# A change to a kernel

A Trainium2 kernel in Tile for eight cores. Each change is traced through the code before it is run; then its result is given, and at the end why.

## The reference

~~~python
import math
import jax, jax.numpy as jnp
from jax import lax
import numpy as np
D_MODEL = 1024
BATCH = 1
SEQ = 2048
DEPTH = 1
MIX_WIDTH = D_MODEL
ATT_WIDTH = MIX_WIDTH // 2
POOL_WIDTH = MIX_WIDTH - ATT_WIDTH
HEAD_DIM = 64
N_Q_HEADS = ATT_WIDTH // HEAD_DIM
N_KV_HEADS = 2
Q_PER_KV = N_Q_HEADS // N_KV_HEADS
KV_WIDTH = N_KV_HEADS * HEAD_DIM
Q_BLOCK = 128
GRID_W = 64
AXIS_ROPE_DIM = HEAD_DIM // 2
ROPE_THETA = 10000.0
POOL_WINDOWS = (2, 4, 8, 16)
N_POOL_GROUPS = len(POOL_WINDOWS)
POOL_GROUP_DIM = POOL_WIDTH // N_POOL_GROUPS
IN_PROJ_WIDTH = ATT_WIDTH + 2 * KV_WIDTH + POOL_WIDTH
D_FF = 2816
CONV_W = 3
N_MOD = 6
EPS = 1e-6
kernel_name = "hybrid_gqa_pool_convffn_adaln_block"
def rmsnorm(x, g):
    xf = x.astype(jnp.float32)
    y = xf * lax.rsqrt(jnp.mean(xf * xf, axis=-1, keepdims=True) + EPS)
    return (y * g.astype(jnp.float32)).astype(x.dtype)
def axial_rope_tables(T):
    rows = T // GRID_W
    row = jnp.repeat(jnp.arange(rows), GRID_W).astype(jnp.float32)
    col = jnp.tile(jnp.arange(GRID_W), rows).astype(jnp.float32)
    inv = 1.0 / (ROPE_THETA ** (jnp.arange(0, AXIS_ROPE_DIM, 2, dtype=jnp.float32) / AXIS_ROPE_DIM))
    ang_r = row[:, None] * inv[None, :]
    ang_c = col[:, None] * inv[None, :]
    return jnp.cos(ang_r), jnp.sin(ang_r), jnp.cos(ang_c), jnp.sin(ang_c)
def rotate_chunk(u, cos, sin):
    half = AXIS_ROPE_DIM // 2
    u1, u2 = u[..., :half], u[..., half:]
    cos = cos[None, :, None, :]
    sin = sin[None, :, None, :]
    return jnp.concatenate([u1 * cos - u2 * sin, u2 * cos + u1 * sin], axis=-1)
def apply_axial_rope(u, tables):
    cr, sr, cc, sc = tables
    uf = u.astype(jnp.float32)
    out = jnp.concatenate([rotate_chunk(uf[..., :AXIS_ROPE_DIM], cr, sr),
                           rotate_chunk(uf[..., AXIS_ROPE_DIM:], cc, sc)], axis=-1)
    return out.astype(u.dtype)
def blocked_gqa(q, k, v):
    B, T = q.shape[0], q.shape[1]
    nb = T // Q_BLOCK
    q = q * jnp.asarray(1.0 / math.sqrt(HEAD_DIM), q.dtype)
    qb = q.reshape(B, nb, Q_BLOCK, N_KV_HEADS, Q_PER_KV, HEAD_DIM).transpose(1, 0, 2, 3, 4, 5)
    def one_block(qblk):
        s = jnp.einsum('bqkgd,bskd->bkgqs', qblk, k).astype(jnp.float32)
        p = jax.nn.softmax(s, axis=-1).astype(v.dtype)
        return jnp.einsum('bkgqs,bskd->bqkgd', p, v)
    o = lax.map(one_block, qb)
    return o.transpose(1, 0, 2, 3, 4, 5).reshape(B, T, N_Q_HEADS * HEAD_DIM)
def centred_mean_minus_self(u, w):
    B, T, C = u.shape
    uf = u.astype(jnp.float32)
    S = jnp.concatenate([jnp.zeros((B, 1, C), jnp.float32), jnp.cumsum(uf, axis=1)], axis=1)
    t = jnp.arange(T)
    lo = jnp.maximum(t - w // 2, 0)
    hi = jnp.minimum(t + w // 2 - 1, T - 1)
    win = S[:, hi + 1] - S[:, lo]
    cnt = (hi - lo + 1).astype(jnp.float32)[None, :, None]
    return (win / cnt - uf).astype(u.dtype)
def pool_mixer(u, w_pool, pool_scale):
    B, T, _ = u.shape
    ug = u.reshape(B, T, N_POOL_GROUPS, POOL_GROUP_DIM)
    pooled = jnp.stack([centred_mean_minus_self(ug[:, :, g], POOL_WINDOWS[g])
                        for g in range(N_POOL_GROUPS)], axis=2)
    mixed = jnp.einsum('btgc,gcd->btgd', pooled, w_pool)
    return mixed.reshape(B, T, POOL_WIDTH) * pool_scale
def conv_gated_ffn(h, w_up, conv_w, conv_b, w_down):
    u = h @ w_up
    up = jnp.pad(u, ((0, 0), (1, 1), (0, 0)))
    u = up[:, :-2] * conv_w[0] + up[:, 1:-1] * conv_w[1] + up[:, 2:] * conv_w[2] + conv_b
    gate, val = u[..., :D_FF], u[..., D_FF:]
    return (jax.nn.silu(gate) * val) @ w_down
def setup_float32(seed: int = 0) -> dict:
    key = jax.random.key(0)
    ks = jax.random.split(key, 16)
    f32 = jnp.float32
    nrm = lambda k, shape, s: jax.random.normal(k, shape, f32) * s
    return {
        "x": nrm(ks[0], (BATCH, SEQ, D_MODEL), 1.0),
        "c": nrm(ks[1], (BATCH, D_MODEL), 1.0),
        "w_ada": nrm(ks[2], (DEPTH, D_MODEL, N_MOD * D_MODEL), 0.5 * D_MODEL ** -0.5),
        "b_ada": nrm(ks[3], (DEPTH, N_MOD * D_MODEL), 0.01),
        "norm1_g": 1.0 + nrm(ks[4], (DEPTH, D_MODEL), 0.02),
        "w_in": nrm(ks[5], (DEPTH, D_MODEL, IN_PROJ_WIDTH), D_MODEL ** -0.5),
        "q_norm_g": 1.0 + nrm(ks[6], (DEPTH, HEAD_DIM), 0.02),
        "k_norm_g": 1.0 + nrm(ks[7], (DEPTH, HEAD_DIM), 0.02),
        "w_pool": nrm(ks[8], (DEPTH, N_POOL_GROUPS, POOL_GROUP_DIM, POOL_GROUP_DIM), POOL_GROUP_DIM ** -0.5),
        "pool_scale": 1.0 + nrm(ks[9], (DEPTH, POOL_WIDTH), 0.1),
        "w_out": nrm(ks[10], (DEPTH, MIX_WIDTH, D_MODEL), MIX_WIDTH ** -0.5),
        "norm2_g": 1.0 + nrm(ks[11], (DEPTH, D_MODEL), 0.02),
        "w_up": nrm(ks[12], (DEPTH, D_MODEL, 2 * D_FF), D_MODEL ** -0.5),
        "conv_w": nrm(ks[13], (DEPTH, CONV_W, 2 * D_FF), CONV_W ** -0.5),
        "conv_b": nrm(ks[14], (DEPTH, 2 * D_FF), 0.01),
        "w_down": nrm(ks[15], (DEPTH, D_FF, D_MODEL), D_FF ** -0.5),
    }
def reference_float32(x, c, w_ada, b_ada, norm1_g, w_in, q_norm_g, k_norm_g, w_pool, pool_scale,
              w_out, norm2_g, w_up, conv_w, conv_b, w_down):
    B, T, D = x.shape
    tables = axial_rope_tables(T)
    c_act = jax.nn.silu(c)
    for l in range(DEPTH):
        mod = c_act @ w_ada[l] + b_ada[l]
        sh1, sc1, g1, sh2, sc2, g2 = [m[:, None, :] for m in jnp.split(mod, N_MOD, axis=-1)]
        h = rmsnorm(x, norm1_g[l]) * (1.0 + sc1) + sh1
        proj = h @ w_in[l]
        o0 = ATT_WIDTH
        o1 = o0 + KV_WIDTH
        o2 = o1 + KV_WIDTH
        q = proj[..., :o0].reshape(B, T, N_Q_HEADS, HEAD_DIM)
        k = proj[..., o0:o1].reshape(B, T, N_KV_HEADS, HEAD_DIM)
        v = proj[..., o1:o2].reshape(B, T, N_KV_HEADS, HEAD_DIM)
        u_pool = proj[..., o2:]
        q = apply_axial_rope(rmsnorm(q, q_norm_g[l]), tables)
        k = apply_axial_rope(rmsnorm(k, k_norm_g[l]), tables)
        att = blocked_gqa(q, k, v)
        pool = pool_mixer(u_pool, w_pool[l], pool_scale[l])
        mix = jnp.concatenate([att, pool], axis=-1) @ w_out[l]
        x = x + g1 * mix
        h2 = rmsnorm(x, norm2_g[l]) * (1.0 + sc2) + sh2
        x = x + g2 * conv_gated_ffn(h2, w_up[l], conv_w[l], conv_b[l], w_down[l])
    return x
_drawn_inputs = setup_float32
def setup_float32(seed=0):
    import zlib
    import numpy as np
    out = dict(_drawn_inputs(seed))
    spreads = {}
    factors = {'b_ada': 5.252,
     'norm1_g': 8.0,
     'q_norm_g': 8.0,
     'k_norm_g': 8.0,
     'pool_scale': 2.97,
     'norm2_g': 8.0,
     'conv_b': 34.441}
    for name, (base, spread) in spreads.items():
        noise = np.random.default_rng([zlib.crc32(name.encode()), seed]).standard_normal(out[name].shape)
        drawn = base * np.exp(spread * noise) if base else spread * noise
        out[name] = __import__('jax').numpy.asarray(drawn.astype(out[name].dtype))
    for name, factor in factors.items():
        out[name] = (out[name] * factor).astype(out[name].dtype)
    return out
def setup_inputs():
    return {k: jnp.asarray(v).astype(jnp.bfloat16) for k, v in setup_float32(0).items()}
def reference(**inputs):
    out = reference_float32(**{k: v.astype(jnp.float32) for k, v in inputs.items()})
    return jax.tree.map(lambda v: v.astype(jnp.bfloat16), out)
~~~

## The kernel

This version passes the check below. Parts that the changes do not touch are left out, as marked.

~~~python
import numpy as np
import concourse.bass as bass
from concourse import mybir
from concourse.libnrt import PhysicalAddress, get_dma_mask_from_physical, logical_to_physical_core_id
F32 = mybir.dt.float32
BF = mybir.dt.bfloat16
FH = mybir.dt.float16
ACT = mybir.ActivationFunctionType
ALU = mybir.AluOpType
AX = mybir.AxisListType
NC = 8
T = 2048
D = 1024
TL = T // NC
KC = D // 128
DFF = 2816
MF = DFF // 128
EPS = 1e-6
GRP = [list(range(NC))]
WINS = (2, 4, 8, 16)
MA = 16
WARM = 18
MSC = 128.0
MSC2 = float(np.array([MSC, MSC], np.float16).view(np.float32)[0])
def input_shard_spec():
    sh = ("core_a", "core_b", "hbm")
    return {"c": (None, sh), "w_ada": (None, sh, None)}
ORDER = list(range(0, 64)) + list(range(192, 256)) + list(range(64, 192))
# ... lines 29 to 57 left out
def kernel(tc, ins, outs):
# ... lines 59 to 65 left out
    def after(inst, prev):
        tc.add_manual_dep(inst.ins, prev.ins.name, sync_dep, reason="order of loads")
        return inst
    with (
        tc.sbuf_pool(name="c", bufs=1) as cp,
        tc.sbuf_pool(name="xw", bufs=1, reuse_waits="tile") as xp,
        tc.sbuf_pool(name="uw", bufs=1, reuse_waits="tile") as up_,
    ):
        pid = nc.sync.partition_id()
# ... lines 75 to 79 left out
        ep = ep_cm.__enter__()
        def banks(tag, n, bufs):
            return lambda name=tag, dt=F32: pp.tile([128, n * (512 if dt == F32 else 1024)], dt, name=name, tag=tag, bufs=bufs)
        psA, psB, psV, psT = banks("a", 2, 2), banks("b", 1, 2), banks("v", 1, 1), banks("t", 1, 1)
        mk = ep.tile([128, TL], FH, name="mk")
        mva = ep.tile([128, 2, 2, 65], BF, name="mva")
        KA = xp.tile([128, NC, 2, TL], FH, name="KA", offset=32768)
        VA = ep.tile([128, NC, 260], BF, name="VA")
        qA = [ep.tile([128, 4, 2, 128], FH, name=f"qA{t}") for t in range(2)]
        zt = [ep.tile([128, 128], FH, name=f"z{i}") for i in range(2)]
        hx = cp.tile([128, 10, 16], BF, name="hx")
        mhalf = cp.tile([128, 8], F32, name="mhalf")
        def constants():
            nc.vector.memset(mhalf[:], -0.5)
            nc.vector.memset(mva[:], 1.0)
            for t in range(2):
                nc.vector.memset(qA[t][64:128, :, 0, :], 0.0)
                nc.vector.memset(qA[t][0:64, :, 1, :], 0.0)
                nc.vector.memset(zt[t][:], 0.0)
                nc.vector.memset(hx[:, 9 * t, :], 0.0)
        x = ins["x"]
        one = cp.tile([128, 1], F32, name="one")
        nc.vector.memset(one[:], 1.0)
        warm = cp.tile([128, 1], F32, name="warm")
        nc.scalar.activation(warm[:], one[:], ACT.Exp)
        constants()
        c_sb = cp.tile([128, 1], BF, name="c_sb")
        nc.sync.dma_start(out=c_sb[:], in_=ins["c"][:, :].rearrange("o p -> p o"))
        wa = xp.tile([128, 6 * D], BF, name="wa", offset=0)
        nc.sync.dma_start(out=wa[:, 0 : 2 * D], in_=ins["w_ada"][0, :, 0 : 2 * D])
        xt = [cp.tile([128, D], BF, name=f"xt{i}") for i in range(2)]
        xh = cp.tile([16, D], BF, name="xh")
        tab = cp.tile([128, 384], F32, name="tab")
        base = nc.sync.snap(pid * TL)
        nc.sync.dma_start(out=xt[0][0:64, :], in_=x[0, bass.ds(base, 64), :])
        nc.sync.dma_start(out=xt[0][64:128, :], in_=x[0, bass.ds(base + 192, 64), :])
        nc.sync.dma_start(out=xt[1][:, :], in_=x[0, bass.ds(base + 64, 128), :])
        nc.scalar.dma_start(out=tab[:], in_=tab_d[bass.ds(nc.scalar.snap(pid_a * 128), 128), :])
        hl = nc.scalar.snap((pid_a * TL + (T - 8)) % T)
# ... lines 119 to 123 left out
        r1 = cp.tile([68, 128], BF, name="r1")
        r2 = cp.tile([128, 128], BF, name="r2")
        r3 = cp.tile([48, 128], BF, name="r3")
        gqk = cp.tile([128, 2, 64], BF, name="gqk")
        cwr = ins["conv_w"][0].flatten().rearrange("(a b) -> a b", b=128)
        rows = lambda a: a.rearrange("(a b) -> a b", b=128)
        nc.gpsimd.dma_start(out=r1[0:48, :], in_=rows(ins["b_ada"][0, :]))
        nc.gpsimd.dma_start(out=r1[48:56, :], in_=rows(ins["norm1_g"][0, :]))
        nc.gpsimd.dma_start(out=r1[56:64, :], in_=rows(ins["norm2_g"][0, :]))
        nc.gpsimd.dma_start(out=r1[64:68, :], in_=rows(ins["pool_scale"][0, :]))
        nc.gpsimd.dma_start(out=gqk[:, 1, :], in_=ins["k_norm_g"][0:1, :].to_broadcast([128, 64]))
        nc.gpsimd.dma_start(out=gqk[:, 0, :], in_=ins["q_norm_g"][0:1, :].to_broadcast([128, 64]))
        wi = xp.tile([128, KC, 1280], BF, name="wi", offset=12288)
        wiv = ins["w_in"][0].rearrange("(k p) n -> p k n", p=128)
        nc.sync.dma_start(out=wi[:, :, 512:768], in_=wiv[:, :, 512:768])
        ce = cp.tile([128, 1], F32, name="ce")
        nc.scalar.activation(ce[:], c_sb[:], ACT.Exp, scale=-1.0)
        nc.vector.tensor_scalar(ce[:], ce[:], 1e38, 1.0, ALU.min, ALU.add)
        cr = cp.tile([128, 1], F32, name="cr")
        nc.vector.reciprocal(cr[:], ce[:])
        ca = cp.tile([128, 1], FH, name="ca")
# ... lines 145 to 147 left out
        idh = cp.tile([128, 128], FH, name="idh")
        nc.vector.tensor_copy(idh[:], idf)
        idb = cp.tile([128, 128], BF, name="idb")
        nc.vector.tensor_copy(idb[:], idf)
        sel = cp.tile([8, 8, 128], FH, name="sel")
        nc.gpsimd.tensor_copy(sel[:], idf[0:8, 0:8].unsqueeze(2).to_broadcast([8, 8, 128]))
        mods = cp.tile([128, 48], F32, name="mods")
        ptl = cp.tile([128, 48], F32, name="ptl")
        pta = [cp.tile([128, NC, 16], F32, name="pta0"), cp.tile([128, NC, 32], F32, name="pta1")]
        def ada_mm(i):
            lo, hi = ((0, 16), (16, 48))[i]
            ps = psV("ada")
            for t in range(lo, hi):
                nc.tensor.matmul(ps[:, t : t + 1], lhsT=wa[:, t * 128 : (t + 1) * 128], rhs=ca[:], start=True, stop=True)
            (nc.vector.tensor_copy if i == 0 else nc.scalar.copy)(ptl[:, lo:hi], ps[:, lo:hi])
        def ada_ag(i):
            lo, hi = ((0, 16), (16, 48))[i]
            with tc.collective(replica_groups=GRP, shared_outs=[pta[i][:]], sems=1) as cc:
                inc = cc.remote_dma_broadcast_einops(pta[i][:], ptl[:, lo:hi], remote_sem=cc.sems[0], repeat="R p f -> S p R f")
                trig = cc.last_trigger
                cc.wait_inc(cc.sems[0], inc, acquire=[pta[i][:]])
            return trig
        def ada_sum(i):
            lo, hi = ((0, 16), (16, 48))[i]
            nc.vector.tensor_reduce(mods[:, lo:hi], pta[i][:].rearrange("p r t -> p t r"), AX.X, ALU.add)
            nc.vector.tensor_add(mods[:, lo:hi], mods[:, lo:hi], cols[:, lo:hi])
        cols = cp.tile([128, 68], F32, name="cols")
        cwc = cp.tile([128, 176], F32, name="cwc")
        pst = psT("rt", BF)
        nc.tensor.transpose(pst[:, 0:68], r1[:, :], idb[0:68, 0:68])
        nc.vector.tensor_copy(cols[:], pst[:, 0:68])
        ada_mm(0)
        wps = psA("warm")
        for i in range(WARM):
            nc.tensor.matmul(wps[:, 0:256], lhsT=wa[:, 0:128], rhs=wa[:, 0:256], start=True, stop=True)
        trig = ada_ag(0)
        ada_sum(0)
        for o in (0, 256):
            after(nc.sync.dma_start(out=wi[:, :, o : o + 256], in_=wiv[:, :, o : o + 256]), trig)
        after(nc.sync.dma_start(out=wa[:, 2 * D : 6 * D], in_=ins["w_ada"][0, :, 2 * D : 6 * D]), trig)
        for o in (768, 1024):
            after(nc.sync.dma_start(out=wi[:, :, o : o + 256], in_=wiv[:, :, o : o + 256]), trig)
        band = up_.tile([128, 2, 4, TL], FH, name="band", offset=57344)
        bandh = up_.tile([16, 4, TL], FH, name="bandh", offset=61440)
        after(nc.sync.dma_start(out=band[:], in_=band_d[bass.ds(nc.sync.snap(pid * 128), 128), :].rearrange("p (t g q) -> p t g q", t=2, g=4)), trig)
        after(nc.sync.dma_start(out=bandh[:], in_=bandh_d[bass.ds(nc.sync.snap(pid * 16), 16), :].rearrange("p (g q) -> p g q", g=4)), trig)
        wpl = cp.tile([128, 4, 128], BF, name="wpl")
        after(nc.sync.dma_start(out=wpl[:], in_=ins["w_pool"][0].rearrange("g c d -> c g d")), trig)
        n1, n2 = cols[:, 48:56], cols[:, 56:64]
        psc, cvb = cols[:, 64:68], cwc[:, 132:176]
        a1 = cp.tile([128, 8], F32, name="a1")
        nc.vector.scalar_tensor_tensor(a1[:], mods[:, 8:16], 1.0, n1, ALU.add, ALU.mult)
        b1 = mods[:, 0:8]
        if True:
            def rstd_of(ms, name, w=1, parts=128):
                r = ep.tile([128, w], F32, name=name)
                nc.vector.tensor_scalar(r[0:parts], ms, EPS, None, ALU.add)
                nc.gpsimd.tensor_tensor(r[0:parts], r[0:parts], mhalf[0:parts, 0:w], ALU.pow)
                return r
            hT = up_.tile([128, KC, 272], FH, name="hT", offset=49152)
            psx = [psB(f"xT{i}", FH)[:].rearrange("p (k c) -> p k c", k=4) for i in range(2)]
            psh = psV("xTh", FH)
            xn0 = None
            for i, (xx, p) in enumerate(((xt[0], 128), (xt[1], 128), (xh, 16))):
                ms = ep.tile([128, 1], F32, name=f"ms{i}")
                sq = ep.tile([128, D], BF, name="sq", bufs=1, tag="sq")
                nc.scalar.activation(sq[0:p], xx[0:p, :], ACT.Square, scale=1.0 / 32, accum_out=ms[0:p])
                r = rstd_of(ms[0:p], f"n1_{i}", 1, p)
                xn = ep.tile([128, D], FH, name="xn", bufs=2 if i < 2 else 1, tag="xn" if i < 2 else "xnh")
                nc.vector.tensor_scalar(xn[0:p], xx[0:p, :], r[0:p], None, ALU.mult)
                xn0 = xn if i == 0 else xn0
                for k in range(KC):
                    o = psx[k // 4][:, k % 4, i * 128 : (i + 1) * 128] if i < 2 else psh[:, k * 128 : k * 128 + p]
                    nc.tensor.transpose(o, xn[0:p, k * 128 : (k + 1) * 128], idh[0:p, 0:p])
            hraw = ep.tile([128, KC, 16], F32, name="hraw")
            nc.vector.tensor_copy(hraw[:], psh[:].rearrange("p (k c) -> p k c", k=KC)[:, :, 0:16])
            wps = psA("warm")
            for i in range(12):
                nc.tensor.matmul(wps[:, 0:256], lhsT=idh[:], rhs=xn0[:, 0:256], start=True, stop=True)
            rg = cp.tile([128, 2, 2, 2, 64], F32, name="rg")
            gf = cp.tile([128, 2, 64], F32, name="gf")
            nc.gpsimd.tensor_copy(gf[:, 1, :], gqk[:, 1, :])
            nc.gpsimd.tensor_scalar(gf[:, 0, :], gqk[:, 0, :], 0.125, 0.0, ALU.mult, ALU.add)
            for z in (1, 0):
                for t in range(2):
                    nc.gpsimd.tensor_mul(rg[:, t, z, 0, :], rope[:, t, 0:64], gf[:, z, :])
                    sv = rope[:, t, 64:128].rearrange("p (a b i) -> p a b i", a=2, b=2)
                    gv = gf[:, z, :].rearrange("p (a b i) -> p a b i", a=2, b=2)
                    ov = rg[:, t, z, 1, :].rearrange("p (a b i) -> p a b i", a=2, b=2)
                    for b in range(2):
                        nc.gpsimd.tensor_mul(ov[:, :, b, :], sv[:, :, b, :], gv[:, :, 1 - b, :])
            def rope_of(ps, nh, t, z, t1, t2, eng=nc.vector):
                pv = ps.rearrange("p (h d) -> p h d", d=64)
# ... lines 241 to 251 left out
            def mean_sq(ps, nh, name):
                sq = ep.tile([128, 512], F32, name="rsq", bufs=1, tag="rsq")
                nc.scalar.activation(sq[:, 0 : nh * 64], ps, ACT.Square, scale=0.125)
                ss = ep.tile([128, nh], F32, name=name)
                nc.vector.tensor_reduce(ss[:], sq[:, 0 : nh * 64].rearrange("p (h d) -> p h d", d=64), AX.X, ALU.add)
                return rstd_of(ss[:], name + "r", nh)
            qp = [ep.tile([128, 512], FH, name=f"qp{t}") for t in range(2)]
            kr = ep.tile([128, 2, 128], FH, name="kr")
            kt1 = ep.tile([128, 2, 128], F32, name="kt1")
            kt2 = ep.tile([128, 2, 128], F32, name="kt2")
            ksq = ep.tile([128, 2, 128], F32, name="ksq")
            kss = ep.tile([128, 4], F32, name="kss")
            def q_mm(t, ps, ks):
                for k in ks:
                    nc.tensor.matmul(ps, lhsT=hT[:, k, t * 128 : (t + 1) * 128], rhs=wi[:, k, 0:512], start=k == 0, stop=k == KC - 1)
            def q_rope(t, ps):
                r = mean_sq(ps, 8, f"q{t}")
                t1 = ep.tile([128, 512], F32, name="rt1", bufs=1, tag="rt1")
                t2 = ep.tile([128, 512], F32, name="rt2", bufs=1, tag="rt2")
                rope_of(ps, 8, t, 0, t1[:], t2[:])
                nc.vector.tensor_mul(
                    qp[t][:].rearrange("p (j g d) -> p j g d", g=2, d=64), t1[:].rearrange("p (g j d) -> p j g d", g=2, d=64),
                    r[:].rearrange("p (g j) -> p j g", g=2).unsqueeze(3).to_broadcast([128, 4, 2, 64]),
                )
            def q_rope_pool(t, ps):
                q = ep.tile([128, 512], F32, name="q_sb")
                nc.scalar.copy(q[:], ps)
                r = mean_sq(q[:], 8, f"q{t}")
                t1 = ep.tile([128, 512], F32, name="rt1", bufs=1, tag="rt1")
                t2 = ep.tile([128, 512], F32, name="rt2", bufs=1, tag="rt2")
                rope_of(q[:], 8, t, 0, t1[:], t2[:], nc.gpsimd)
                nc.gpsimd.tensor_mul(
                    qp[t][:].rearrange("p (j g d) -> p j g d", g=2, d=64), t1[:].rearrange("p (g j d) -> p j g d", g=2, d=64),
                    r[:].rearrange("p (g j) -> p j g", g=2).unsqueeze(3).to_broadcast([128, 4, 2, 64]),
                )
            def q_T(t):
                pt = psT("qT", FH)
                for j in range(4):
                    nc.tensor.transpose(pt[:, j * 128 : (j + 1) * 128], qp[t][:, j * 128 : (j + 1) * 128], idh[:])
                ptv = pt[:, 0:512].rearrange("p (j c) -> p j c", j=4)
                nc.vector.tensor_copy(qA[t][0:64, :, 0, :], ptv[0:64])
                nc.vector.tensor_copy(qA[t][64:128, :, 1, :], ptv[64:128])
            ut = [up_.tile([128, 512], FH, name=f"ut{i}", offset=53504 + i * 1024) for i in range(3)]
            pooled = up_.tile([128, 4, TL], BF, name="pooled", offset=63488)
            cat = ep.tile([128, 2, KC, 128], BF, name="cat")
            catT = [cat[:, t] for t in range(2)]
            def pool_in(t, ps, ks):
                p, c0 = (128, t * 128) if t < 2 else (16, 256)
                for k in ks:
                    nc.tensor.matmul(ps[0:p, 0:512], lhsT=hT[:, k, c0 : c0 + p], rhs=wi[:, k, 768:1280], start=k == 0, stop=k == KC - 1)
                if ks[-1] == KC - 1:
                    nc.scalar.copy(ut[t][0:p, :], ps[0:p, 0:512])
            def pool_sums(h):
                ps = (psV, psT)[h]("sums", F32)
                for i in range(2):
                    g = 2 * h + i
                    for t in range(3):
                        p = 128 if t < 2 else 16
                        rhs = band[:, t, g, :] if t < 2 else bandh[:, g, :]
                        nc.tensor.matmul(ps[:, i * 256 : (i + 1) * 256], lhsT=ut[t][0:p, g * 128 : (g + 1) * 128], rhs=rhs, start=t == 0, stop=t == 2)
                nc.scalar.copy(pooled[:, 2 * h : 2 * h + 2, :], ps[:].rearrange("p (g q) -> p g q", g=2))
            def pool_mix(h):
                ps = (psV, psT)[h]("pmix", F32)
                for i in range(2):
                    g = 2 * h + i
                    nc.tensor.matmul(ps[:, i * 256 : (i + 1) * 256], lhsT=wpl[:, g, :], rhs=pooled[:, g, :], start=True, stop=True)
                for i in range(2):
                    g = 2 * h + i
                    nc.scalar.mul(cat[:, :, 4 + g, :], ps[:, i * 256 : (i + 1) * 256].rearrange("p (t q) -> p t q", t=2), psc[:, g : g + 1])
            ht = ep.tile([128, KC, 16], F32, name="ht")
            def halo_h():
                nc.vector.tensor_mul(ht[:], hraw[:], a1[:].unsqueeze(2).to_broadcast([128, KC, 16]))
                nc.vector.tensor_add(hT[:, :, 256:272], ht[:], b1.unsqueeze(2).to_broadcast([128, KC, 16]))
            ORDERED = {mybir.EngineType.PE, mybir.EngineType.Activation, mybir.EngineType.DVE}
# ... lines 326 to 331 left out
            for i, k in enumerate((0, 4, 1, 5, 2, 6, 3, 7)):
                for t in range(2):
                    nc.tensor.matmul(kvp[t][:, 0:256], lhsT=hT[:, k, t * 128 : (t + 1) * 128], rhs=wi[:, k, 512:768], start=i == 0, stop=i == KC - 1)
            q0 = psA("q0")[:, 0:512]
            q1 = psA("q1")[:, 0:512]
            q_mm(0, q0, range(8))
            halo_h()
# ... lines 339 to 352 left out
            for t in range(2):
                nc.tensor.transpose(pt[:, t * 128 : (t + 1) * 128], kr[:, t, :], idh[:])
            nc.scalar.copy(mk[:], pt[:, 0:256])
            cc_cm = tc.collective(replica_groups=GRP, shared_outs=[KA[:], VA[:], pta[1][:]], sems=3)
# ... lines 357 to 365 left out
            q_rope_pool(1, q1)
            u0, u1 = psB("u0"), psB("u1")
            pool_in(0, u0, range(5))
            q_T(0)
# ... lines 370 to 373 left out
            cc.wait_inc(cc.sems[2], i3, acquire=[pta[1][:]])
            cc_cm.__exit__(None, None, None)
            chain = [trig] * 3
            def load(o, i):
                d = after(nc.sync.dma_start(out=o, in_=i), chain[-3])
                chain.append(d)
            att = [ep.tile([128, 8, 64], BF, name=f"att{t}") for t in range(2)]
            units = [(t, j) for t in range(2) for j in range(4)]
            mxs = {}
            def scores(c):
                u, ch = divmod(c, 4)
                t, j = units[u]
                if ch == 0:
                    mxs[u] = ep.tile([128, 4, 2], F32, name="mx", bufs=2, tag="mx")
                ps = psA("s")[:].rearrange("p (g n) -> p g n", g=2)
                for g in range(2):
                    p = slice(64 * g, 64 * g + 64)
                    nc.tensor.matmul(ps[:, 1 - g, :], lhsT=qA[t][p, j, g, :], rhs=KA[p, 2 * ch : 2 * ch + 2, g, :], start=True, stop=True)
                nc.vector.tensor_reduce(mxs[u][:, ch, :], ps, AX.X, ALU.max)
            def row_max(u):
                m2 = ep.tile([128, 2], F32, name="m2", bufs=2, tag="m2")
                nc.vector.tensor_reduce(m2[:], mxs[u][:].rearrange("p c g -> p g c"), AX.X, ALU.max)
                nc.vector.tensor_scalar(zt[u % 2][:].rearrange("p (a b) -> p a b", a=2)[:, :, 0], m2[:], -1.0 / MSC, None, ALU.mult)
            def max_rows(u):
                t, j = units[u]
                pz = psT("zT", FH)
                nc.tensor.transpose(pz[:, 0:128], zt[u % 2][:], idh[:])
                nc.scalar.copy(qA[t][64:128, j, 0, :], pz[64:128, 0:128])
                nc.scalar.copy(qA[t][0:64, j, 1, :], pz[0:64, 0:128])
            def probs(u, kp):
                t, j = units[u]
                st = psB("st")
                for i in range(4):
                    kk, g = i // 2, i % 2
                    nc.tensor.matmul(
                        st[:, i * 128 : (i + 1) * 128], lhsT=KA[:, kp, g, kk * 128 : (kk + 1) * 128], rhs=qA[t][:, j, g, :],
                        start=True, stop=True,
                    )
                pe = ep.tile([128, 512], BF, name="pe", tag="pe", bufs=5)
                nc.scalar.activation(pe[:], st[:], ACT.Exp)
                return pe
            def values(kp, pe, pv):
                for i in range(4):
                    kk, g = i // 2, i % 2
                    nc.tensor.matmul(
                        pv[:, g * 65 : g * 65 + 65], lhsT=pe[:, i * 128 : (i + 1) * 128],
                        rhs=VA[:, kp, kk * 130 + g * 65 : kk * 130 + g * 65 + 65],
                        start=kp == 0 and i == 0, stop=kp == 7 and i >= 2, skip_group_check=True,
                    )
            def normalise(u, pv):
                t, j = units[u]
                pvv = pv[:, 0:130].rearrange("p (g d) -> p g d", g=2)
                rs = ep.tile([128, 2], F32, name="rs", bufs=2, tag="rs")
                nc.vector.reciprocal(rs[:], pvv[:, :, 64])
                nc.vector.tensor_mul(
                    att[t][:].rearrange("p (g j) d -> p g j d", g=2)[:, :, j, :], pvv[:, :, 0:64],
                    rs[:].unsqueeze(2).to_broadcast([128, 2, 64]),
                )
            def conv_cols():
                pc = psT("ct", BF)
                nc.tensor.transpose(pc[:, 0:128], r2[:, :], idb[:])
                nc.tensor.transpose(pc[:, 128:176], r3[:, :], idb[0:48, 0:48])
                nc.scalar.copy(cwc[:], pc[:, 0:176])
            a2 = ep.tile([128, 8], F32, name="a2")
            b2 = mods[:, 24:32]
            gb = [ep.tile([128, D], FH, name="g1bc"), cp.tile([128, D], FH, name="g2bc")]
            g1b, g2b = gb
            gc = [ep.tile([128, 8], FH, name=f"gc{i}") for i in range(2)]
            gr = ep.tile([8, 2, 128], FH, name="gr")
            def gates():
                nc.vector.scalar_tensor_tensor(a2[:], mods[:, 32:40], 1.0, n2, ALU.add, ALU.mult)
                for i, o in ((0, 16), (1, 40)):
                    nc.vector.tensor_copy(gc[i][:], mods[:, o : o + 8])
            def gates_T():
                pg = psT("gT", FH)
                for i in range(2):
                    nc.tensor.transpose(pg[0:8, i * 128 : (i + 1) * 128], gc[i][:], idh[:])
                nc.scalar.copy(gr[:], pg[0:8, 0:256].rearrange("p (i c) -> p i c", i=2))
            def gate_bc(i, n):
                ps = psT("gbc", F32)
                for k in range(4):
                    nc.tensor.matmul(ps[:, k * 128 : (k + 1) * 128], lhsT=sel[:, n * 4 + k, :], rhs=gr[:, i, :], start=True, stop=True)
                nc.scalar.copy(gb[i][:, n * 512 : (n + 1) * 512], ps[:])
            x1 = [cp.tile([128, D], FH, name=f"x1_{t}") for t in range(2)]
            h2T = cp.tile([128, KC, 258], BF, name="h2T")
            hm = ep.tile([128, 16], BF, name="hm")
            def att_cols(t, ks):
                af = att[t][:].rearrange("p h d -> p (h d)")
                pt = psT("attT", BF)
                for i, k in enumerate(ks):
                    nc.tensor.transpose(pt[:, i * 128 : (i + 1) * 128], af[:, k * 128 : (k + 1) * 128], idb[:])
                nc.scalar.copy(catT[t][:, ks[0] : ks[-1] + 1 : ks[1] - ks[0], :], pt[:, 0 : len(ks) * 128].rearrange("p (k c) -> p k c", c=128))
            def mix_part(t, n, ps, ks, last):
                for k in ks:
                    nc.tensor.matmul(ps, lhsT=catT[t][:, k, :], rhs=wo[:, k, n * 512 : (n + 1) * 512], start=False, stop=last and k == ks[-1])
            def fold_gate():
                for k in (4, 5, 6, 7, 0, 1, 2, 3):
                    nc.gpsimd.tensor_mul(wo[:, k, :], wo[:, k, :], g1b[:])
            def mix_x(t, n, ps):
                nc.tensor.matmul(ps, lhsT=idb[:], rhs=xt[t][:, n * 512 : (n + 1) * 512], start=True, stop=False)
            def squares(t, n, ps):
                if n == 0:
                    n2r[t] = ep.tile([128, 2], F32, name=f"s2_{t}")
                sq = ep.tile([128, 512], BF, name="sq2", bufs=2, tag="sq2")
                nc.scalar.activation(sq[:], ps, ACT.Square, scale=1.0 / 32, accum_out=n2r[t][:, n : n + 1])
            def copy_x1(t, n, ps):
                (nc.scalar.copy if t and n else nc.vector.tensor_copy)(x1[t][:, n * 512 : (n + 1) * 512], ps)
            n2r = {}
            dgs = {}
            def norm2_rstd(t):
                ss = n2r[t]
                s1 = ep.tile([128, 1], F32, name=f"s3_{t}")
                nc.vector.tensor_add(s1[:], ss[:, 0:1], ss[:, 1:2])
                r = rstd_of(s1[:], f"n2_{t}")
                dgs[t] = ep.tile([128, 128], FH, name=f"dg{t}")
                nc.vector.tensor_scalar(dgs[t][:], idh[:], r[:], None, ALU.mult)
            def norm2_T(t, h, ps):
                for i in range(4):
                    k = 4 * h + i
                    nc.tensor.matmul(ps[:, i * 128 : (i + 1) * 128], lhsT=x1[t][:, k * 128 : (k + 1) * 128], rhs=dgs[t][:], start=True, stop=True)
                n2r[t, h] = ps
            def norm2_out(t, ks):
                for k in ks:
                    s = n2r[t, k // 4][:, k % 4 * 128 : k % 4 * 128 + 128]
                    if t == 0:
                        o = h2T[:, k, 1:257].rearrange("p (a b) -> p a b", b=64)[:, 0:4:3, :]
                        nc.vector.tensor_scalar(o, s.rearrange("p (a b) -> p a b", b=64), a2[:, k : k + 1], b2[:, k : k + 1], ALU.mult, ALU.add)
                    elif k >= 4:
                        nc.scalar.activation(h2T[:, k, 65:193], s, ACT.Identity, scale=a2[:, k : k + 1], bias=b2[:, k : k + 1])
                    else:
                        nc.vector.tensor_scalar(h2T[:, k, 65:193], s, a2[:, k : k + 1], b2[:, k : k + 1], ALU.mult, ALU.add)
            def halo():
                nc.vector.tensor_copy(hm[:, 0:8], h2T[:, :, 1])
                nc.vector.tensor_copy(hm[:, 8:16], h2T[:, :, 256])
                with tc.collective(replica_groups=GRP, shared_outs=[hx[:]], sems=1) as cc:
                    inc = cc.remote_dma_broadcast_einops(hx[:, 1:9, :], hm[:], remote_sem=cc.sems[0], repeat="R p f -> S p R f")
                    cc.wait_inc(cc.sems[0], inc, acquire=[hx[:]])
            def halo_in():
                nc.vector.tensor_copy(h2T[:, :, 0], hx[:, bass.ds(pid_v, 1), 8:16].rearrange("p o k -> p (o k)"))
                nc.vector.tensor_copy(h2T[:, :, 257], hx[:, bass.ds(pid_v + 2, 1), 0:8].rearrange("p o k -> p (o k)"))
            mix = {}
            plan = {}
            def at(slot, f, *args):
                plan.setdefault(slot, []).append((f, args))
            def mix_start(t, n):
                if t == 0:
                    mix[t, n] = psT("mix", F32)[:]
                else:
                    mix[t, n] = psA("mix")[:, 0:512]
            at(14, q_T, 1)
            at(1, ada_sum, 1)
            at(2, gates)
            at(3, gates_T)
            for i in range(4):
                at(4 + i, gate_bc, i // 2, i % 2)
            at(7, fold_gate)
            at(30, conv_cols)
            at(35, att_cols, 0, (0, 1, 2, 3))
            for n in range(2):
                at(38 + 8 * n, mix_start, 0, n)
                at(38 + 8 * n, lambda n: mix_x(0, n, mix[0, n]), n)
                for i, ks in enumerate(((4, 5), (6, 7), (0, 1), (2, 3))):
                    at(38 + 8 * n + i, lambda n, ks, i: mix_part(0, n, mix[0, n], ks, i == 3), n, ks, i)
                at(42 + 8 * n, lambda n: squares(0, n, mix[0, n]), n)
                at(42 + 8 * n, lambda n: copy_x1(0, n, mix[0, n]), n)
            at(51, att_cols, 1, (0, 2))
            at(52, norm2_rstd, 0)
            for h in range(2):
                at(54 + 2 * h, lambda h: norm2_T(0, h, psT("h2T")), h)
                for i in range(2):
                    at(54 + 2 * h + i, norm2_out, 0, (4 * h + 2 * i, 4 * h + 2 * i + 1))
            at(58, halo)
            for n in range(2):
                at(52 + n, mix_start, 1, n)
                at(52 + n, lambda n: mix_x(1, n, mix[1, n]), n)
                for i, ks in enumerate(((4, 5), (6, 7), (0, 2))):
                    at(54 + 2 * i + n, lambda n, ks: mix_part(1, n, mix[1, n], ks, False), n, ks)
            if True:
                scores(0)
                u2 = psA("u2")
                pool_in(2, u2, range(4))
                scores(1)
                pool_in(2, u2, range(4, 8))
                scores(2)
                pool_sums(0)
                scores(3)
                pool_sums(1)
                load(r2[:, :], cwr[0:128, :])
                load(r3[0:4, :], cwr[128:132, :])
                load(r3[4:48, :], rows(ins["conv_b"][0, :]))
                wo = cp.tile([128, KC, D], BF, name="wo")
                wov = ins["w_out"][0].rearrange("(k p) n -> p k n", p=128)
                for k in range(0, KC, 2):
                    load(wo[:, k : k + 2, :], wov[:, k : k + 2, :])
                wuv = ins["w_up"][0].rearrange("(k p) (z n) -> p k z n", p=128, z=2)
                wua = [up_.tile([128, KC, 2, 256], BF, name=f"wua{i}", offset=i * 8192) for i in range(MA // 2)]
# ... lines 570 to 572 left out
                wdv = ins["w_down"][0].rearrange("(k p) n -> p k n", p=128)
                wd0 = xp.tile([128, 16, D], BF, name="wd0", offset=0)
                for k in range(0, 16, 4):
                    load(wd0[:, k : k + 4, :], wdv[:, k : k + 4, :])
                row_max(0)
                scores(4)
                pool_mix(0)
                max_rows(0)
                scores(5)
                pool_mix(1)
                pes, pvs = {}, {}
                def pv_step(s2):
                    u2, kp2 = divmod(s2, 8)
                    if kp2 == 0:
                        pvs[u2] = psV("pv")
                    values(kp2, pes.pop(s2), pvs[u2])
                for s in range(67):
                    u, kp = divmod(s, 8)
                    if s >= 10 and kp == 2:
                        normalise(u - 1, pvs.pop(u - 1))
                    if kp % 2 == 0 and s + 12 < 64:
                        scores(s // 2 + 6)
                    if kp == 3 and u + 1 < 8:
                        row_max(u + 1)
                    if kp == 5 and u + 1 < 8:
                        max_rows(u + 1)
                    if s < 64:
                        pes[s] = probs(u, kp)
                    if kp == 3:
                        pv_step(s - 3)
                    if 2 <= s < 66 and kp != 2:
                        pv_step(s - 2)
                    for f, args in plan.get(s, ()):
                        f(*args)
                att_cols(1, (1, 3))
                for n in range(2):
                    mix_part(1, n, mix[1, n], (1, 3), True)
                wps = psB("warm")
                for i in range(5):
                    nc.tensor.matmul(wps[:], lhsT=idb[:], rhs=xt[1][:, 0:512], start=True, stop=True)
                squares(1, 0, mix[1, 0])
                copy_x1(1, 0, mix[1, 0])
                squares(1, 1, mix[1, 1])
                copy_x1(1, 1, mix[1, 1])
                halo_in()
                norm2_rstd(1)
                for h in range(2):
                    norm2_T(1, h, (psT, psV)[h]("h2T"))
                norm2_out(1, range(KC))
                ms_cm.__exit__(None, None, None)
        ep_cm.__exit__(None, None, None)
        pp_cm.__exit__(None, None, None)
        with tc.sbuf_pool(name="late", bufs=1, reuse_waits="tile") as lp, tc.psum_pool(name="ps2", bufs=1, reuse_waits="tile") as p2:
            wub = lp.tile([128, KC, 2, (MF - MA) * 128], BF, name="wub")
            for z in range(2):
                nc.sync.dma_start(out=wub[:, :, z, :], in_=wuv[:, :, z, MA * 128 :])
            wd1 = xp.tile([128, 6, D], BF, name="wd1", offset=32768)
            nc.sync.dma_start(out=wd1[:], in_=wdv[:, 16:22, :])
            wds = [wd0[:, k, :] for k in range(16)] + [wd1[:, k, :] for k in range(6)]
            ends = lambda a: a.rearrange("p (a b) -> p a b", b=64)[:, 0:4:3, :]
            aT = lp.tile([128, MF, TL], BF, name="aT")
            for m in range(MF):
                pss = [p2.tile([128, 512], F32, name="u", tag="u", bufs=8) for _ in range(2)]
                res = []
                for z, f in enumerate((m, MF + m)):
                    ps = pss[z]
                    for k in (0, 4, 1, 5, 2, 6, 3, 7):
                        w = wua[m // 2][:, k, z, m % 2 * 128 : m % 2 * 128 + 128] if m < MA else wub[:, k, z, (m - MA) * 128 : (m - MA + 1) * 128]
                        nc.tensor.matmul(ps[:, 0:258], lhsT=w, rhs=h2T[:, k, :], start=k == 0, stop=k == 7)
                    t0 = lp.tile([128, TL], F32, name="t0", tag="t0", bufs=2)
                    cw = lambda i: cwc[:, i * 44 + f : i * 44 + f + 1]
                    nc.scalar.activation(t0[:], ps[:, 1:257], ACT.Identity, scale=cw(1), bias=cvb[:, f : f + 1])
                    nc.vector.scalar_tensor_tensor(t0[:], ps[:, 0:256], cw(0), t0[:], ALU.mult, ALU.add)
                    t2 = lp.tile([128, TL], F32 if z == 0 else BF, name="t2", tag=f"t2{z}", bufs=3)
                    nc.vector.scalar_tensor_tensor(t2[:], ps[:, 2:258], cw(2), t0[:], ALU.mult, ALU.add)
                    res.append(t2)
                sg = lp.tile([128, TL], BF, name="sg", tag="sg", bufs=3)
                nc.scalar.activation(sg[:], res[0][:], ACT.Silu)
                nc.gpsimd.tensor_mul(aT[:, m, 0:128].rearrange("p (a b) -> p a b", b=64), ends(sg[:]), ends(res[1][:]))
                nc.gpsimd.tensor_mul(aT[:, m, 128:256], sg[:, 64:192], res[1][:, 64:192])
            pieces = [(0, 0, 512), (0, 512, 512), (1, 0, 512), (1, 512, 256), (1, 768, 256)]
            evs = [up_.tile([128, NC, w], BF, name=f"ev{i}", offset=i * 8192) for i, (t, c0, w) in enumerate(pieces)]
            ov = out[0].rearrange("(r s) d -> s r d", s=TL)
            with tc.collective(replica_groups=GRP, shared_outs=[e[:] for e in evs], sems=len(pieces)) as cc:
                for i, (t, c0, w) in enumerate(pieces):
                    ps = p2.tile([128, 512], F32, name="dn", tag="u", bufs=8)
                    for k in range(MF):
                        nc.tensor.matmul(ps[:, 0:w], lhsT=aT[:, k, t * 128 : (t + 1) * 128], rhs=wds[k][:, c0 : c0 + w], start=k == 0, stop=k == MF - 1)
                    sl = slice(c0, c0 + w)
                    to = lp.tile([128, 512], F32, name="to", bufs=2, tag="to")
                    nc.vector.tensor_mul(to[:, 0:w], ps[:, 0:w], g2b[:, sl])
                    ob = lp.tile([128, w], BF, name=f"ob{i}")
                    nc.vector.tensor_add(ob[:], to[:, 0:w], x1[t][:, sl])
                    ev = evs[i]
                    for arm in tc.SwitchCoreId([mybir.EngineType.Pool, mybir.EngineType.SP], n=128):
# ... lines 668 to 675 left out
                        else:
# ... lines 677 to 683 left out
                            for p0, p1, s0 in sp:
                                nc.sync.dma_start(out=ov[s0 : s0 + p1 - p0, 0, sl], in_=ob[p0:p1, :])
                                nc.sync.dma_start(out=ov[s0 : s0 + p1 - p0, 1:NC, sl], in_=ev[p0:p1, 1:NC, :])
~~~

## The check

Each version is built for the chip and then run in the instruction-level simulator with its race detector on. The run must end, and the outputs must be finite and agree with the reference within bounds. A version can fail by a data race, a semaphore race, a deadlock, NaN or inf, wrong values, a read of memory that it has not written, or a refusal by the build. The simulator fills memory that was never written with NaN and refuses most reads of bytes that still belong to an earlier tile. Tile gives a tile its slot at its first write; tiles of one tag take their slots in the order in which the code first writes them, while other ready work may be reordered; a deadlock over slots is found when the kernel is built.

## Change 1, to the kernel above

~~~diff
--- before.py
+++ after.py
@@ -409,7 +409,7 @@
                         st[:, i * 128 : (i + 1) * 128], lhsT=KA[:, kp, g, kk * 128 : (kk + 1) * 128], rhs=qA[t][:, j, g, :],
                         start=True, stop=True,
                     )
-                pe = ep.tile([128, 512], BF, name="pe", tag="pe", bufs=5)
+                pe = ep.tile([128, 512], BF, name="pe", tag="pe", bufs=7)
                 nc.scalar.activation(pe[:], st[:], ACT.Exp)
                 return pe
             def values(kp, pe, pv):
@@ -465,10 +465,11 @@
                 nc.scalar.copy(catT[t][:, ks[0] : ks[-1] + 1 : ks[1] - ks[0], :], pt[:, 0 : len(ks) * 128].rearrange("p (k c) -> p k c", c=128))
             def mix_part(t, n, ps, ks, last):
                 for k in ks:
-                    nc.tensor.matmul(ps, lhsT=catT[t][:, k, :], rhs=wo[:, k, n * 512 : (n + 1) * 512], start=False, stop=last and k == ks[-1])
-            def fold_gate():
+                    nc.tensor.matmul(ps, lhsT=catT[t][:, k, :], rhs=wo[:, k, n * 512 : (n + 1) * 512], start=t == 0 and k == 4, stop=last and k == ks[-1])
+            def fold_gate(n):
                 for k in (4, 5, 6, 7, 0, 1, 2, 3):
-                    nc.gpsimd.tensor_mul(wo[:, k, :], wo[:, k, :], g1b[:])
+                    w = wo[:, k, n * 512 : (n + 1) * 512]
+                    nc.gpsimd.tensor_mul(w, w, g1b[:, n * 512 : (n + 1) * 512])
             def mix_x(t, n, ps):
                 nc.tensor.matmul(ps, lhsT=idb[:], rhs=xt[t][:, n * 512 : (n + 1) * 512], start=True, stop=False)
             def squares(t, n, ps):
@@ -476,15 +477,20 @@
                     n2r[t] = ep.tile([128, 2], F32, name=f"s2_{t}")
                 sq = ep.tile([128, 512], BF, name="sq2", bufs=2, tag="sq2")
                 nc.scalar.activation(sq[:], ps, ACT.Square, scale=1.0 / 32, accum_out=n2r[t][:, n : n + 1])
+            def add_x(n, ps):
+                sl = slice(n * 512, (n + 1) * 512)
+                nc.vector.tensor_add(x1[0][:, sl], ps, xt[0][:, sl])
             def copy_x1(t, n, ps):
                 (nc.scalar.copy if t and n else nc.vector.tensor_copy)(x1[t][:, n * 512 : (n + 1) * 512], ps)
             n2r = {}
             dgs = {}
-            def norm2_rstd(t):
+            def norm2_rstd(t, between=None):
                 ss = n2r[t]
                 s1 = ep.tile([128, 1], F32, name=f"s3_{t}")
                 nc.vector.tensor_add(s1[:], ss[:, 0:1], ss[:, 1:2])
                 r = rstd_of(s1[:], f"n2_{t}")
+                if between:
+                    between()
                 dgs[t] = ep.tile([128, 128], FH, name=f"dg{t}")
                 nc.vector.tensor_scalar(dgs[t][:], idh[:], r[:], None, ALU.mult)
             def norm2_T(t, h, ps):
@@ -521,21 +527,21 @@
                 else:
                     mix[t, n] = psA("mix")[:, 0:512]
             at(14, q_T, 1)
-            at(1, ada_sum, 1)
-            at(2, gates)
+            at(0, ada_sum, 1)
+            at(1, gates)
             at(3, gates_T)
-            for i in range(4):
-                at(4 + i, gate_bc, i // 2, i % 2)
-            at(7, fold_gate)
+            for n in range(2):
+                at(8 + 2 * n, gate_bc, 0, n)
+                at(8 + 2 * n, fold_gate, n)
+                at(18 + 2 * n, gate_bc, 1, n)
             at(30, conv_cols)
             at(35, att_cols, 0, (0, 1, 2, 3))
             for n in range(2):
                 at(38 + 8 * n, mix_start, 0, n)
-                at(38 + 8 * n, lambda n: mix_x(0, n, mix[0, n]), n)
                 for i, ks in enumerate(((4, 5), (6, 7), (0, 1), (2, 3))):
                     at(38 + 8 * n + i, lambda n, ks, i: mix_part(0, n, mix[0, n], ks, i == 3), n, ks, i)
-                at(42 + 8 * n, lambda n: squares(0, n, mix[0, n]), n)
-                at(42 + 8 * n, lambda n: copy_x1(0, n, mix[0, n]), n)
+                at(42 + 8 * n, lambda n: add_x(n, mix[0, n]), n)
+                at(43 + 8 * n, lambda n: squares(0, n, x1[0][:, n * 512 : (n + 1) * 512]), n)
             at(51, att_cols, 1, (0, 2))
             at(52, norm2_rstd, 0)
             for h in range(2):
@@ -550,14 +556,13 @@
                     at(54 + 2 * i + n, lambda n, ks: mix_part(1, n, mix[1, n], ks, False), n, ks)
             if True:
                 scores(0)
-                u2 = psA("u2")
+                scores(1)
+                u2 = psB("u2")
                 pool_in(2, u2, range(4))
-                scores(1)
+                scores(2)
                 pool_in(2, u2, range(4, 8))
-                scores(2)
+                scores(3)
                 pool_sums(0)
-                scores(3)
-                pool_sums(1)
                 load(r2[:, :], cwr[0:128, :])
                 load(r3[0:4, :], cwr[128:132, :])
                 load(r3[4:48, :], rows(ins["conv_b"][0, :]))
@@ -576,9 +581,10 @@
                     load(wd0[:, k : k + 4, :], wdv[:, k : k + 4, :])
                 row_max(0)
                 scores(4)
-                pool_mix(0)
+                pool_sums(1)
                 max_rows(0)
                 scores(5)
+                pool_mix(0)
                 pool_mix(1)
                 pes, pvs = {}, {}
                 def pv_step(s2):
@@ -586,7 +592,7 @@
                     if kp2 == 0:
                         pvs[u2] = psV("pv")
                     values(kp2, pes.pop(s2), pvs[u2])
-                for s in range(67):
+                for s in range(66):
                     u, kp = divmod(s, 8)
                     if s >= 10 and kp == 2:
                         normalise(u - 1, pvs.pop(u - 1))
@@ -594,13 +600,14 @@
                         scores(s // 2 + 6)
                     if kp == 3 and u + 1 < 8:
                         row_max(u + 1)
-                    if kp == 5 and u + 1 < 8:
+                    if kp == 6 and u + 1 < 8:
                         max_rows(u + 1)
                     if s < 64:
                         pes[s] = probs(u, kp)
-                    if kp == 3:
+                    if kp == 4 and s < 64:
+                        pv_step(s - 4)
                         pv_step(s - 3)
-                    if 2 <= s < 66 and kp != 2:
+                    if 2 <= s < 66 and kp not in (2, 3):
                         pv_step(s - 2)
                     for f, args in plan.get(s, ()):
                         f(*args)
@@ -608,14 +615,13 @@
                 for n in range(2):
                     mix_part(1, n, mix[1, n], (1, 3), True)
                 wps = psB("warm")
-                for i in range(5):
+                for i in range(9):
                     nc.tensor.matmul(wps[:], lhsT=idb[:], rhs=xt[1][:, 0:512], start=True, stop=True)
                 squares(1, 0, mix[1, 0])
                 copy_x1(1, 0, mix[1, 0])
                 squares(1, 1, mix[1, 1])
                 copy_x1(1, 1, mix[1, 1])
-                halo_in()
-                norm2_rstd(1)
+                norm2_rstd(1, halo_in)
                 for h in range(2):
                     norm2_T(1, h, (psT, psV)[h]("h2T"))
                 norm2_out(1, range(KC))
@@ -631,6 +637,8 @@
             wds = [wd0[:, k, :] for k in range(16)] + [wd1[:, k, :] for k in range(6)]
             ends = lambda a: a.rearrange("p (a b) -> p a b", b=64)[:, 0:4:3, :]
             aT = lp.tile([128, MF, TL], BF, name="aT")
+            for _ in range(2):
+                p2.tile([128, 512], F32, name="skip", tag="u", bufs=8)
             for m in range(MF):
                 pss = [p2.tile([128, 512], F32, name="u", tag="u", bufs=8) for _ in range(2)]
                 res = []
~~~

### Trace

1. The hunks in order:
 - Tag "pe" goes from 5 to 7 slots of [128, 512] BF.
 - `mix_part` gets `start=t == 0 and k == 4`. `fold_gate` is split into column halves.
 - `add_x` is new: PSUM plus xt[0] into x1[0]. `norm2_rstd` gains a callback.
 - Slots move for `ada_sum`, `gates`, `gate_bc`, `fold_gate`; `mix_x` for t=0 goes away; `squares` for t=0 reads x1.
 - The prologue takes u2 from tag "b" rather than "a" and moves `pool_sums(1)` and `pool_mix(0)`.
 - The main loop is `range(66)` instead of `range(67)`. `max_rows` moves to kp 6. The `pv_step` calls at kp 2, 3 and 4 are regrouped.
 - The tail has 9 warm matmuls, and `halo_in` runs inside `norm2_rstd`.
 - Two "skip" tiles of tag "u" are added.

2. pe slots: is 7 enough? At kp 0 and 1 the loop does `pv_step(s - 2)`. At kp 2 and 3 there is none.
 - Trips s=8, 9: values for 6, 7. s=10, 11: none. s=12: values for 8, 9, 10.
 - At s=12, before the values, live tiles are 8, 9, 10, 11, 12. That is five of seven.
 - First unit: s=2 and 3 do nothing, and s=4 does 0, 1, 2. s=5 does 3, s=6 does 4, s=7 does 5.
 - Last: s=60 does 56, 57, 58; s=63 does 61; s=64 (kp 0) does 62; s=65 (kp 1) does 63.
 Every pe is popped once and in order, so `start=kp == 0 and i == 0` and the stop flags still fall on the right matmuls. The growth is 2 × 1024 bytes per partition. The pool total cannot be formed from the printed lines.

3. psV has one slot. Does pv of unit u+1 wait for a reader that is traced too late? `normalise(u - 1, ...)` is called at kp 2 of unit u, and the first `values` of unit u comes at kp 4, after it. The values of unit u-1 end at kp 1. Before the loop, "sums" and then "pmix" of h=0 use psV, each read by its copy before the next. No cycle arises.

4. Which trips call `normalise`? The line is `if s >= 10 and kp == 2: normalise(u - 1, pvs.pop(u - 1))`.
 - s=10: u=1, normalise(0). s=18: normalise(1). s=34: normalise(3). s=58: u=7, normalise(6).
 - normalise(7) needs u=8, kp=2, which is s=66.
 - `range(67)` ended on s=66. `range(66)` ends on s=65, with u=8, kp=1.
 Is it called anywhere else? The line between the last loop hunk and the tail hunk is the unchanged `att_cols(1, (1, 3))`. No `at(...)` entry names `normalise`. The tail hunk adds only warm matmuls and the callback. So pvs[7] is filled but never read, and normalise(7) does not exist in this version.

5. What does normalise(7) write? units[7] = (1, 3). It writes `att[1]` viewed as (g j) with j=3, that is heads 3 and 7: columns 192..255 and 448..511.
 Other writers of att[1] are units 4, 5, 6, with j=0, 1, 2: heads 0, 4, 1, 5, 2, 6. `att` is allocated without a memset, and `constants()` does not touch it. So these 128 columns have no writer.

6. Who reads them? `att_cols(1, (1, 3))` transposes `af[:, 128:256]`, heads 2 and 3, and `af[:, 384:512]`, heads 6 and 7. Both cover unwritten columns. The earlier `att_cols(1, (0, 2))` at s=51 reads heads 0, 1, 4, 5, from units 4 and 5; normalise(5) ran at s=50, so that read is sound. The read after the loop is on every schedule, on every core, and goes to catT[1], then mix[1, n], then x1[1] and the output.

7. The mix group for t=0: without `mix_x`, is its first matmul marked? The order at 38 + 8n is (4, 5), (6, 7), (0, 1), (2, 3), so k=4 comes first with start=True. The Trainium skill's PSUM page says such a matmul clears the has_written bits of its bank and overwrites. The tile is one psT bank with no other group open in it. For t=1 `mix_x` still starts the group. `add_x` takes one PSUM input and one SBUF input on VectorE, within that page's limit of one PSUM tensor input.

8. psT has one slot. mix[0, 0] lives from s=38 to `add_x` at 42. `max_rows` falls at s=38 and 46 (kp 6), traced before the plan entries of its trip, so zT precedes mix_start both times. mix[0, 1] lives 46 to 50, att_cols comes at 51, and zT at 54 precedes `norm2_T`. At 14, zT precedes `q_T`; the `gbc` tiles at 8, 10, 18, 20 are copied out at once. In the prologue, psT holds sums(1), zT, pmix(1) in turn, each with its reader ahead of the next writer.

9. max_rows(u+1) at kp 6 still comes before probs(u+1, 0) two trips later. row_max at kp 3 precedes it, and scores(s // 2 + 6) at kp 2 of s=2 is chunk 7, the last of unit 1. The order holds.

10. Gates: `ada_sum` at 0, `gates` at 1, `gates_T` at 3, then gate_bc(0, n) and fold_gate(n) in the same trip. Each fold half reads only the g1b half just written, and the first mix_part is at 38. gate_bc(1, n) at 18 and 20 fills g2b, which is read after the loop. x1[0] halves are written at 42 and 50 and squared at 43 and 51; norm2_rstd(0) is at 52.

11. u2 on tag "b": both slots were u0 and u1, each read by its `nc.scalar.copy`. u2's own copy to ut[2] precedes pool_sums and the first "st". The skip tiles are never written, and a slot is given at first write, so they hold none. `halo_in` needs only hx; moving it past rstd leaves its readers, the FFN matmuls on h2T, behind it.

12. Weighing: the one fault found is the lost trip s=66. It is certain on every schedule: the transposes of att[1] read heads 3 and 7 that nothing wrote. The simulator holds NaN there, so were the read itself let through, it would give NaN; the first thing met is the read of unwritten memory. The unseen total of the pe pool is a lesser risk. The forecast is a failure by an unwritten read, with NaN as the next likely form.

Verdict before the run: it reads memory that it has not written, or goes out of bounds (chance of passing: 3 in 100).

### Result

The version produced NaN or inf.

~~~text
concourse.bass_interp.WorkerFailure: Worker process crashed during simulation: 1 (exit code 1), 2 (exit code 1), 3 (exit code 1), 4 (exit code 1), 5 (exit code 1), 6 (exit code 1), 7 (exit code 1), 8 (exit code 1)
Worker 1 raised bass_rust.NonfiniteError: attT_1663 has 16384 nan elements, 50%
(The other workers' errors are in this exception's `raised`, and on stderr.)
~~~

## Trying a fix

Steps 4 to 6 found it. `attT_1663` is the tile of `att_cols(1, (1, 3))`: its used area is 128 × 256 = 32768 elements. Heads 3 and 7 supply 128 × 128 = 16384 of them, the reported 50%. `range(66)` drops `normalise(7, ...)`; restoring trip s=66 supplies it.

~~~diff
--- before.py
+++ after.py
@@ -593,5 +593,5 @@
                         pvs[u2] = psV("pv")
                     values(kp2, pes.pop(s2), pvs[u2])
-                for s in range(66):
+                for s in range(67):
                     u, kp = divmod(s, 8)
                     if s >= 10 and kp == 2:
~~~

Trip s=66 has u=8 and kp=2, so only `normalise(7, pvs.pop(7))` runs; `values` for step 63 came at s=65, and the plan has no entry at 66. Columns 192..255 and 448..511 of att[1] are then written before their transposes. No slot or space is added. The remaining risk is a fault later in the kernel that the NaN hid, such as in the regrouped mix and norm work; the trace found none there. Chance of passing: 94 in 100.

The patched version passed the check.

The pass confirms that trip s=66 fills the columns and that no later fault had hidden behind the NaN in the simulator; the patched version was not run on a chip. It cures the fault: every unit is normalised ahead of its transposes. It gives up only the shortened `range(66)`. The same call, `normalise(7, pvs.pop(7))`, placed between the loop and `att_cols(1, (1, 3))`, would serve too.

## Why change 1 failed

The rule is from the code: every unit's attention has to be normalised into `att` before it is transposed. Before the change the last trip of `range(67)` did that for unit 7; no memset covers `att`, so nothing else stands in for the lost write.

On a chip the harm is real, by the code: two heads of 128 tokens per core would be whatever bytes lay there, and they enter `mix[1, n]` and the output (not run).

The trace in hindsight. Steps 4 to 6 decided it and hold: the lost trip, the columns without a writer, and their reader.

Step 12 is false in "the first thing met is the read of unwritten memory": the check let that read pass and raised NonfiniteError. The NaN form stood there only as next likely.

Step 11's "each read by its `nc.scalar.copy`" rests partly on left-out lines: of u0 only `range(5)` is printed, and no use of u1. The patched version leaves the lines on slots and gates as the change made them, so its pass settles those doubts for the simulator, including the pe space that step 2 could not total.

To carry over. When a software-pipelined loop is shortened, evaluate each guarded call at every index that is dropped and check that the final unit's epilogue still runs somewhere before its reader.
